# A change to a kernel

A Trainium2 kernel in raw Bass. Each change is traced through the code before it is run; then its result is given, and at the end why.

## The inputs

From the reference program:

~~~python
D_MODEL = 2048
BATCH = 1
SEQ = 256
DEPTH = 1
M_HEADS = 4
M_HEAD_DIM = 256
M_WIDTH = M_HEADS * M_HEAD_DIM
M_CHUNK = 64
M_CONV = 4
A_HEADS = 8
A_HEAD_DIM = 128
A_WIDTH = A_HEADS * A_HEAD_DIM
MOBA_BLOCK = 256
MOBA_TOPK = 3
Q_CHUNK = 16
REL_BUCKETS = 32
REL_MAX_DIST = 128
N_GROUPS = 4
EXP_PER_GROUP = 8
N_EXPERTS = N_GROUPS * EXP_PER_GROUP
TOP_K_IN_GROUP = 2
D_FF_EXPERT = 256
N_BRANCH = 2
RMS_EPS = 1e-6
LN_EPS = 1e-5
IN_COLS = 4 * M_WIDTH + 2 * M_HEADS + 3 * A_WIDTH + N_BRANCH * D_MODEL
kernel_name = 'hybrid_mlstm_moba_hmoe'
_drawn_inputs = setup_inputs
def setup_inputs(seed: int = 0) -> dict:
    key = jax.random.key(seed)
    ks = jax.random.split(key, 20)
    f32 = jnp.float32
    def nrm(k, shape, scale):
        return jax.random.normal(k, shape, f32) * scale
    i_bias = nrm(ks[4], (DEPTH, M_HEADS), 0.1)
    f_bias = jnp.linspace(3.0, 6.0, M_HEADS, dtype=f32)[None, :] + nrm(ks[5], (DEPTH, M_HEADS), 0.1)
    return {
        'x': nrm(ks[0], (BATCH, SEQ, D_MODEL), 1.0),
        'norm1_g': 1.0 + nrm(ks[1], (DEPTH, D_MODEL), 0.02),
        'w_in': nrm(ks[2], (DEPTH, D_MODEL, IN_COLS), D_MODEL ** -0.5),
        'conv_w': nrm(ks[3], (DEPTH, M_CONV, 2 * M_WIDTH), M_CONV ** -0.5),
        'if_bias': jnp.concatenate([i_bias, f_bias], axis=-1),
        'mnorm_g': 1.0 + nrm(ks[6], (DEPTH, M_WIDTH), 0.02),
        'w_branch_m': nrm(ks[7], (DEPTH, M_WIDTH, D_MODEL), M_WIDTH ** -0.5),
        'w_branch_a': nrm(ks[8], (DEPTH, A_WIDTH, D_MODEL), A_WIDTH ** -0.5),
        'w_out': nrm(ks[9], (DEPTH, D_MODEL, D_MODEL), D_MODEL ** -0.5),
        'rel_bias': nrm(ks[10], (REL_BUCKETS, A_HEADS), 0.5),
        'norm2_g': 1.0 + nrm(ks[11], (DEPTH, D_MODEL), 0.02),
        'w_grp': nrm(ks[12], (DEPTH, D_MODEL, N_GROUPS), D_MODEL ** -0.5),
        'b_grp': nrm(ks[13], (DEPTH, N_GROUPS), 0.01),
        'w_exp': nrm(ks[14], (DEPTH, D_MODEL, N_EXPERTS), D_MODEL ** -0.5),
        'b_exp': nrm(ks[15], (DEPTH, N_EXPERTS), 0.01),
        'w1': nrm(ks[16], (DEPTH, N_EXPERTS, D_MODEL, D_FF_EXPERT), D_MODEL ** -0.5),
        'w3': nrm(ks[17], (DEPTH, N_EXPERTS, D_MODEL, D_FF_EXPERT), D_MODEL ** -0.5),
        'w2': nrm(ks[18], (DEPTH, N_EXPERTS, D_FF_EXPERT, D_MODEL), D_FF_EXPERT ** -0.5),
        'final_g': 1.0 + nrm(ks[19], (D_MODEL,), 0.02),
    }
def setup_inputs(seed=0):
    import zlib
    import numpy as np
    out = dict(_drawn_inputs(seed))
    spreads = {}
    factors = {'mnorm_g': 3.285, 'b_grp': 4.928, 'b_exp': 11.581, 'final_g': 8.509, 'norm2_g': 2.76}
    for name, (base, spread) in spreads.items():
        noise = np.random.default_rng([zlib.crc32(name.encode()), seed]).standard_normal(out[name].shape)
        drawn = base * np.exp(spread * noise) if base else spread * noise
        out[name] = __import__('jax').numpy.asarray(drawn.astype(out[name].dtype))
    for name, factor in factors.items():
        out[name] = (out[name] * factor).astype(out[name].dtype)
    return out
~~~

## The kernel

This version passes the check below. Parts that the changes do not touch are left out, as marked.

~~~python
from contextlib import ExitStack, contextmanager
import numpy as np
import concourse.bass as bass
from concourse import mybir
F32 = mybir.dt.float32
F32R = mybir.dt.float32r
I32 = mybir.dt.int32
ALU = mybir.AluOpType
ACT = mybir.ActivationFunctionType
AX = mybir.AxisListType
ds = bass.ds
P = 128
T = 256
TT = T // P
D = 2048
DC = D // P
M_HEADS, M_DIM = 4, 256
M_WIDTH = M_HEADS * M_DIM
A_HEADS, A_DIM = 8, 128
A_WIDTH = A_HEADS * A_DIM
CONV = 4
BUCKETS, MAX_DIST = 32, 128
GROUPS, PER_GROUP = 4, 8
EXPERTS = GROUPS * PER_GROUP
FF = 256
FC = FF // P
RMS_EPS, LN_EPS = 1e-6, 1e-5
MASKED = -1e30
COL_QK, COL_V, COL_O = 0, 2 * M_WIDTH, 3 * M_WIDTH
COL_IF = 4 * M_WIDTH
COL_QA = COL_IF + 2 * M_HEADS
COL_KA, COL_VA = COL_QA + A_WIDTH, COL_QA + 2 * A_WIDTH
COL_GATES = COL_VA + A_WIDTH
UNIT = 256
HALF_K = DC // 2
RAW = 4
PAIR_HALVES = 4
UNITS_QK = 2 * M_WIDTH // UNIT
UNITS_QKA = 2 * A_WIDTH // UNIT
UNITS_VO = 2 * M_WIDTH // UNIT
UNITS_VA = A_WIDTH // UNIT
UNITS_GATES = 2 * D // UNIT
UNITS_BRANCH = D // UNIT
UNITS_OUT = D // UNIT
UNIT_QKA = UNITS_QK
UNIT_VO = UNIT_QKA + UNITS_QKA
UNIT_VA = UNIT_VO + UNITS_VO
UNIT_GATES = UNIT_VA + UNITS_VA
UNIT_BRANCH = UNIT_GATES + UNITS_GATES
UNIT_OUT = UNIT_BRANCH + UNITS_BRANCH
UNITS = UNIT_OUT + UNITS_OUT
HALVES = 2 * UNITS
SLOTS = 64
PAIRS = 2 * T
CHUNKS = T // SLOTS
GROUPS_OUT = TT * D // 512
REV = 384
G1_ROW, CONV_ROW, MN_ROW = 0, DC, DC + CONV * DC
G2_ROW = MN_ROW + M_WIDTH // P
PARAM_ROWS = G2_ROW + DC
def bucket_onehot():
    n = np.arange(T)
    half = BUCKETS // 2
    large = half + (np.log(np.maximum(n, 1).astype(np.float32) / half)
                    / np.log(MAX_DIST / half) * (BUCKETS - half)).astype(np.int32)
    bucket = np.where(n < half, n, np.minimum(large, BUCKETS - 1))[::-1]
    return (np.arange(BUCKETS)[:, None] == bucket[None, :]).astype(np.float32)
class Steps:
    def __init__(self, eng, sem):
        self.eng, self.sem, self.n, self.loops = eng, sem, 0, []
    def done(self, ins):
        ins.then_inc(self.sem, 1)
        self.n += 1
        value = self.n
        for i, per in self.loops:
            value = i * per + value
        self.eng.wait_ge(self.sem, value)
    @contextmanager
    def loop(self, start, end, per):
        entered = self.n
        with self.eng.Fori(start, end) as i:
            self.n -= start * per
            self.loops.append((i, per))
            yield i
            self.loops.pop()
            assert self.n == entered - start * per + per, (self.n - entered + start * per, per)
        self.n = entered + (end - start) * per
def layer(nc, x, norm1_g, w_in, conv_w, if_bias, mnorm_g, w_branch_m, w_branch_a, w_out, rel_bias,
          norm2_g, w_grp, b_grp, w_exp, b_exp, w1, w3, w2, final_g, onehot, out):
    ctx = ExitStack()
    with ctx:
        place = {"at": 2048, "end": 229 * 1000}
        def sb(name, shape, dt=F32, at=None):
            size = int(np.prod(shape[1:])) * 4
            where = place["at"] if at is None else at
            if at is None:
                place["at"] += (size + 31) // 32 * 32
            assert where + size <= place["end"], (name, where + size)
            return nc.alloc_sbuf_tensor_at(name, shape, dt, offset=where)
        def sem(name):
            return ctx.enter_context(nc.semaphore(name))
        KB = 1024
        AT_TOK = place["at"]
        AT_ACT = AT_TOK + 24 * KB
        AT_WRAW = AT_ACT + 32 * KB
        AT_WSPLIT = AT_WRAW + 32 * KB
        AT_GATES = AT_WSPLIT + 32 * KB
        AT_QK = AT_GATES + 32 * KB
        AT_SMALL = AT_QK + 32 * KB
# ... lines 110 to 128 left out
        ident = sb("ident", [P, P])
# ... lines 130 to 132 left out
        before = sb("before", [P, P])
# ... lines 134 to 139 left out
        AT_PHASE = place["at"]
        pick = sb("pick", [M_HEADS, M_HEADS, P])
# ... lines 142 to 148 left out
        aaT = negMT = sb("row_by_head", [M_HEADS, T])
        negM = sb("negM", [P, TT, M_HEADS])
# ... lines 151 to 154 left out
        AT_CONV = place["at"]
# ... lines 156 to 161 left out
        AT_EARLY = AT_CONV + 20 * KB
# ... lines 163 to 196 left out
        AT_SEL = place["at"]
# ... lines 198 to 206 left out
        ps = ctx.enter_context(nc.psum_tensor("ps", [P, 8, 512], F32))
        rev_dram = nc.dram_tensor("rev_dram", (A_HEADS, REV), F32, kind="Internal").ap()
# ... lines 209 to 211 left out
        rounded, split, used, acc_free = sem("rounded"), sem("split"), sem("used"), sem("acc_free")
# ... lines 213 to 224 left out
        aa_turned, aaT_ready, aa_spread, negM_ready, negM_turned, negMT_ready, mt_ready, expm_ready = (
            sem(n) for n in ("aa_turned", "aaT_ready", "aa_spread", "negM_ready", "negM_turned",
                             "negMT_ready", "mt_ready", "expm_ready"))
# ... lines 228 to 266 left out
        def group_place(g):
            return g % 4 // 2, g // 4 * 2 + g % 2
        def halves_sum(bank):
            return bank.rearrange("p (a n) -> p n a", a=2)
        def by_most(eng, experts):
            eng.wait_ge(tab_ready, 1)
            most = eng.value_load(most_i[0:1, 0:1], min_val=0, max_val=T)
            with eng.If(most < SLOTS + 1):
                experts(1)
            with eng.Else():
                experts(CHUNKS)
            eng.end_ifs()
        @contextmanager
        def passes(eng, chunks, steps=None, per=0):
            if chunks == 1:
                yield 0
            elif steps is None:
                with eng.Fori(0, chunks) as c:
                    yield c
            else:
                with steps.loop(0, chunks, per) as c:
                    yield c
# ... lines 289 to 294 left out
            def load(slot, src, half):
                if half is not None:
                    sp.wait_ge(split, half + (1 - RAW))
                sp.dma_start(wraw[:, slot], src).then_inc(raw_loaded[slot], 16)
            def pair(col, half):
                for q in range(PAIR_HALVES):
                    load(q, win_v[:, q % 2, :, ds(col + (q // 2) * UNIT, UNIT)],
                         None if half is None else half + q)
            def pairs(start, units, col, unit):
                with sp.Fori(start, units // 2) as i:
                    pair(i * (2 * UNIT) + col, i * PAIR_HALVES + 2 * unit)
# ... lines 306 to 323 left out
            def load_hidden(b, e):
                sp.dma_start(w13[b][:, 0], w1_v[:, e]).then_inc(w13_loaded[b], 16)
                sp.dma_start(w13[b][:, 1], w3_v[:, e]).then_inc(w13_loaded[b], 16)
            def load_rows(slot, e_of):
                for h in range(2):
                    cols = slice(h * (D // 2), (h + 1) * (D // 2))
                    for b in range(2):
                        sp.dma_start(w2s[b][:, slot, :, cols],
                                     w2_v[:, e_of(b), :, cols]).then_inc(w2_loaded[slot][h], 16)
# ... lines 333 to 340 left out
                def next_hidden(i):
                    for b in range(2):
                        sp.wait_ge(h_summed, i * (2 * chunks) + (2 * chunks + b))
                        load_hidden(b, ds(i * 2 + (b + 2), 1))
# ... lines 345 to 361 left out
        def _(pool):
            steps = Steps(pool, pool_s)
            for primed in (silu_done, hm_turned, ha_summed, br_lo, y_sum, y_ready, x2_ready, h_summed, mix_turned, hid_turned,
                           hid_ready, hidT_ready, mixT_ready, y_summed, ys_ready, scattered, added):
                pool.sem_inc(primed, 1)
            for m in (ident, flip, before, mask_ts, mask_st, pick):
                last = pool.memset(m[:], 0.0)
            pool.memset(upto[:], 1.0)
            pool.memset(power[:], -0.5)
            steps.done(pool.memset(ones[:], 1.0))
            def choose(m, keep, fill, base, pattern, mult):
                return pool.affine_select(out=m[:], in_=m[:], compare_op=keep, fill=fill, base=base,
                                          pattern=pattern, channel_multiplier=mult)
            choose(ident, ALU.not_equal, 1.0, 0, [[-1, P]], 1)
            choose(flip, ALU.not_equal, 1.0, -(P - 1), [[1, P]], 1)
            choose(upto, ALU.is_ge, 0.0, 0, [[1, P]], -1)
            choose(before, ALU.is_ge, 1.0, 0, [[-1, P]], 1)
            choose(mask_ts, ALU.is_ge, MASKED, 0, [[-1, P]], 1)
            choose(mask_st, ALU.is_ge, MASKED, 0, [[1, P]], -1)
            choose(pick, ALU.not_equal, 1.0, 0, [[-1, M_HEADS], [0, P]], 1).then_inc(consts, 1)
            def root(col, n, turn):
                pool.wait_ge(root_go, turn)
                pool.tensor_tensor(stat[:, col:col + n], stat[:, col:col + n], power[:, 0:n], ALU.pow).then_inc(root_done, 1)
            root(2, TT, 1)
            pool.wait_ge(acc_free, UNIT_GATES)
            with steps.loop(0, M_HEADS, 1) as i:
                pool.wait_ge(hm_turned, i + 1)
                pool.wait_ge(ha_summed, i * 2 + 1)
                pool.tensor_copy(pick_now[:], pick[:, ds(i, 1)])
                pool.tensor_copy(qk_now[:, 0:4], qk[:, ds(i * 4, 4)])
                steps.done(pool.tensor_copy(qk_now[:, 4:8], qk[:, ds(i * 4 + 16, 4)]))
                q_now = qk_now[:, 4:8].rearrange("p (a k) t -> p a k t", k=2)[:, :, 0]
                pool.tensor_copy(v_now[:, 0], tok[:, 0, :, ds(i * M_DIM, M_DIM)])
                pool.tensor_scalar(q_now, q_now, float(A_DIM) ** -0.5, None, ALU.mult)
                pool.tensor_copy(v_now[:, 1], tok[:, 2, :, ds(i * M_DIM, M_DIM)]).then_inc(staged, 1)
                root(36, 2, i + 2)
            pool.wait_ge(x2_ready, UNITS_OUT + 1)
            pool.iota(iota_e[:], pattern=[[1, EXPERTS]], base=-SLOTS, channel_multiplier=0,
                      allow_small_or_imprecise_dtypes=True)
            pool.iota(iota_s[:], pattern=[[1, PAIRS]], base=0, channel_multiplier=0,
                      allow_small_or_imprecise_dtypes=True)
            pool.iota(iota_c[:], pattern=[[SLOTS, CHUNKS], [1, SLOTS]], base=0,
                      channel_multiplier=0, allow_small_or_imprecise_dtypes=True).then_inc(iotas, 1)
            root(22, TT, M_HEADS + 2)
            for t in range(TT):
                pool.wait_ge(h2hi_ready, t + 1)
                pool.tensor_tensor(h2lo[:, t], h2n[:, t], h2hi[:, t].bitcast(F32), ALU.subtract).then_inc(h2lo_ready, 1)
            root(42, TT, M_HEADS + 3)
        @block.scalar
        def _(act):
            steps = Steps(act, act_s)
            act.dma_start(param_rows[G1_ROW:CONV_ROW], norm1_g.rearrange("(r c) -> r c", c=P)).then_inc(par_loaded, 16)
# ... lines 414 to 426 left out
            def round_half(q, turn, half):
                act.wait_ge(raw_loaded[q % RAW], turn)
                if half is not None:
                    act.wait_ge(used, half - 1)
                act.activation(wsplit[:, q % 2, :, 0], wraw[:, q % RAW], ACT.Copy).then_inc(rounded, 1)
            def round_ahead(u, unit, i, last=False):
                for q in (2 * u + 2, 2 * u + 3):
                    round_half(q, i * 16 + (16 * (unit // 2 + q // RAW) + 16),
                               i * PAIR_HALVES + (2 * unit + q))
# ... lines 436 to 448 left out
            def round_one(unit, q, i):
                round_half(q, i * 16 + (16 * (unit // 2 + q // RAW) + 16), i * PAIR_HALVES + (2 * unit + q))
            def conv_sigmoid(u, n):
                act.wait_ge(conv_ready, n + 1)
                act.wait_ge(silu_done, n + 1)
                act.activation(csig[:], conv[:, u], ACT.Sigmoid).then_inc(conv_sig, 1)
            def conv_pair(i):
                for u in range(2):
# ... lines 457 to 460 left out
                    if not (isinstance(i, int) and i > 0 and u == 1):
                        round_one(0, 2 * u + 4, i)
                    act.wait_ge(acc_free, n + 1)
                    for b in range(2):
                        last = act.activation(conv[:, u, b], pre[:, b, 0:T], ACT.Copy,
# ... lines 466 to 477 left out
            for unit, units in ((UNIT_QKA, UNITS_QKA), (UNIT_VO, UNITS_VO)):
                with act.Fori(0, units // 2) as i:
                    for u in range(2):
                        round_ahead(u, unit, i)
            act.wait_ge(acc_free, UNIT_VA)
            act.activation(tok[:, 1], tok[:, 1], ACT.Sigmoid).then_inc(o_ready, 1)
            with act.Fori(0, UNITS_VA // 2) as i:
# ... lines 485 to 488 left out
            with act.Fori(0, M_HEADS) as i:
                def ahead(q):
                    round_half(q, i * 32 + (16 * (UNIT_GATES // 2 + q // RAW) + 16),
                               i * 8 + (2 * UNIT_GATES + q))
# ... lines 493 to 512 left out
                ahead(9)
                act.wait_ge(acc_free, i * 4 + (UNIT_GATES + 4))
                act.activation(gates[:, ds(i * 8, 8)], gates[:, ds(i * 8, 8)], ACT.Sigmoid).then_inc(gate_sig, 1)
            round_one(UNIT_BRANCH, 2, 0)
            def y_round(n):
                act.wait_ge(y_sum, n + 2)
                act.activation(act_split[:, ds(n * 2, 2), 0], bsum[:, 0], ACT.Copy).then_inc(y_hi, 1)
            def branch_pair(i):
                for u in range(2):
                    round_one(UNIT_BRANCH, 2 * u + 3, i)
                    if u == 1 or not isinstance(i, int):
                        y_round(i * 2 + (u - 1))
                    round_one(UNIT_BRANCH, 2 * u + 4, i)
# ... lines 526 to 533 left out
            def x2T_copy(u, n):
                act.wait_ge(x2_turned, n + 1)
                act.activation(x2T[:, u], ps[:, u], ACT.Copy).then_inc(x2T_ready, 1)
# ... lines 537 to 609 left out
        def _(pe):
            pe.wait_ge(consts, 1)
            pe.wait_ge(par_loaded, 16 * 9)
            pe.transpose(ps[:, 7, 0:PARAM_ROWS], param_rows[:], ident[0:PARAM_ROWS, 0:PARAM_ROWS]).then_inc(param_turned, 1)
            pe.matmul(ps[0:A_HEADS, 6, 0:T], relb[:], onehot_s[:], start=True, stop=True).then_inc(rev_summed, 1)
            pe.wait_ge(param_ready, 1)
            pe.wait_ge(rev_ready, 1)
# ... lines 617 to 624 left out
            def channel_half(banks, q, first, last_half):
                w = wsplit[:, q % 2]
                for b in range(2):
                    for k in range(HALF_K):
                        a = act_of(q, k)
                        pe.matmul(banks[b], w[:, k, 0, b * P:(b + 1) * P], a, start=first and k == 0,
                                  stop=False)
                        last = pe.matmul(banks[b][:, 0:T], w[:, k, 1, b * P:(b + 1) * P], a[:, 0],
                                         start=False, stop=last_half and k == HALF_K - 1)
                last.then_inc(used, 1)
            def act_of(q, k):
                return act_split[:, (q % 2) * HALF_K + k]
            def token_half(banks, q, first, last_half, rows_half=None):
                rows_half = q % 2 if rows_half is None else rows_half
                w = wsplit[:, q % 2]
                for t in range(TT):
                    for k in range(HALF_K):
                        a = act_of(rows_half, k)
                        pe.matmul(banks[t], a[:, 0, t * P:(t + 1) * P], w[:, k], start=first and k == 0,
                                  stop=False)
                        last = pe.matmul(banks[t][:, 0:UNIT], a[:, 1, t * P:(t + 1) * P], w[:, k, 0],
                                         start=False, stop=last_half and k == HALF_K - 1)
                last.then_inc(used, 1)
            def half(kind, q, half_no, unit_no, bank=0):
                pe.wait_ge(split, half_no + 1)
                if q % 2 == 0 and unit_no is not None:
                    pe.wait_ge(acc_free, unit_no - 1)
                u = (q // 2) % 2
                kind([ps[:, bank + 2 * u], ps[:, bank + 2 * u + 1]], q, q % 2 == 0, q % 2 == 1)
            def stage_pair(kind, unit, i):
                for q in range(PAIR_HALVES):
                    half(kind, q, i * PAIR_HALVES + (2 * unit + q), i * 2 + (unit + q // 2))
            def stage(kind, unit, start, units):
                with pe.Fori(start, units // 2) as i:
                    stage_pair(kind, unit, i)
            for q in range(PAIR_HALVES):
                pe.wait_ge(bank_free, min(DC, (q + 1) * HALF_K))
                half(channel_half, q, q, None)
            stage(channel_half, 0, 1, UNITS_QK)
            pe.wait_ge(wif_ready, 1)
            for t in range(TT):
                out_if = ps[:, 4, t * 16:(t + 1) * 16]
                for k in range(DC):
                    pe.matmul(out_if, act_split[:, k, 0, t * P:(t + 1) * P], wif[:, k], start=k == 0, stop=False)
                    last = pe.matmul(out_if[:, 0:8], act_split[:, k, 1, t * P:(t + 1) * P], wif[:, k, 0],
                                     start=False, stop=k == DC - 1)
            last.then_inc(if_summed, 1)
            stage(channel_half, UNIT_QKA, 0, UNITS_QKA)
            pe.wait_ge(ls_ready, 1)
            pe.matmul(ps[:, 5, 0:4], upto[:], lst[:, 0], start=True, stop=True)
            pe.matmul(ps[:, 5, 4:8], ones[:], lst[:, 0], start=True, stop=False)
            pe.matmul(ps[:, 5, 4:8], upto[:], lst[:, 1], start=False, stop=True).then_inc(cum_summed, 1)
            stage(token_half, UNIT_VO, 0, UNITS_VO)
            pe.wait_ge(aa_ready, 1)
            for t in range(TT):
                last = pe.transpose(ps[0:M_HEADS, 6, t * P:(t + 1) * P], aa[:, t], ident[:])
            last.then_inc(aa_turned, 1)
            for i in range(UNITS_VA // 2):
                if i == 1:
                    pe.wait_ge(aaT_ready, 1)
                    for h in range(M_HEADS):
                        last = pe.matmul(ps[:, 4 + h // 2, (h % 2) * T:(h % 2 + 1) * T], pick[:, h], aaT[:],
                                         start=True, stop=True)
                    last.then_inc(aa_spread, 1)
                stage_pair(token_half, UNIT_VA, i)
            pe.wait_ge(negM_ready, 1)
            for t in range(TT):
                last = pe.transpose(ps[0:M_HEADS, 6, t * P:(t + 1) * P], negM[:, t], ident[:])
            last.then_inc(negM_turned, 1)
            pe.wait_ge(negMT_ready, 1)
            pe.wait_ge(flip_loaded, 16 * A_HEADS)
            with pe.Fori(0, M_HEADS) as i:
                def gate_half(q):
                    half(channel_half, q, i * 8 + (2 * UNIT_GATES + q), i * 4 + (UNIT_GATES + q // 2))
                gate_half(0)
                pe.wait_ge(staged, i + 1)
                pe.wait_ge(br_lo, i + 1)
                for a in range(2):
                    q_h, k_h, bias = qk_now[:, 4 + 2 * a], qk_now[:, 5 + 2 * a], bias_flipped[:, ds(i * 2 + a, 1)]
                    bank = ps[:, 4 + a]
                    pe.matmul(bank[:, 0:P], q_h[:, 0:P], k_h[:, 0:P], start=True, stop=False)
                    pe.matmul(bank[:, 0:P], flip[:], bias[:, 0, P:T], start=False, stop=True)
                    pe.matmul(bank[:, P:REV], q_h[:, P:T], k_h[:], start=True, stop=False)
                    pe.matmul(bank[:, P:REV], flip[:], bias[:, 0], start=False, stop=True).then_inc(logits, 1)
                for k in range(2):
                    pe.matmul(ps[:, 6, 0:T], qk_now[:, 2 + k, 0:P], qk_now[:, k], start=k == 0, stop=k == 1)
                for k in range(2):
                    pe.matmul(ps[:, 6, T:REV], qk_now[:, 2 + k, P:T], qk_now[:, k, P:T], start=k == 0, stop=k == 1)
                pe.matmul(ps[:, 7, 0:T], pick_now[:], negMT[:], start=True, stop=True).then_inc(scores, 1)
                for q in (1, 2, 3):
                    gate_half(q)
                for a in range(2):
                    pe.wait_ge(prob_ready, i * 2 + (a + 1))
                    for c in range(3):
                        last = pe.transpose(ps[:, 4 + a, c * P:(c + 1) * P], prob[:, a, c * P:(c + 1) * P], ident[:])
                    last.then_inc(prob_turned, 1)
                pe.wait_ge(scored_ready, i + 1)
                for t, parts in enumerate(([(0, 0)], [(1, 0), (2, 1)])):
                    for n, (c, s) in enumerate(parts):
                        s_t = scored[:, c * P:(c + 1) * P]
                        first, end = n == 0, n == len(parts) - 1
                        pe.matmul(ps[:, 6 + t, 0:M_DIM], s_t, v_now[:, 0, s], start=first, stop=end)
                    for n, (c, s) in enumerate(parts):
                        s_t = scored[:, c * P:(c + 1) * P]
                        first, end = n == 0, n == len(parts) - 1
                        last = pe.matmul(ps[:, 6 + t, M_DIM:M_DIM + 1], s_t, ones[:, 0:1], start=first, stop=end)
                last.then_inc(num_summed, 1)
                gate_half(4)
                gate_half(5)
                for a in range(2):
                    pe.wait_ge(probT_ready, i * 2 + (a + 1))
                    v_h = v_now[:, 1, :, a * P:(a + 1) * P]
                    pe.matmul(ps[:, 4 + a, 0:T], v_h[:, 0], probT[:, a, 0:T], start=True, stop=False)
                    pe.matmul(ps[:, 4 + a, P:T], v_h[:, 1], probT[:, a, T:REV], start=False, stop=True).then_inc(ha_summed, 1)
                pe.wait_ge(hm_ready, i + 1)
                for c in range(2):
                    for t in range(TT):
                        last = pe.transpose(ps[:, 6, c * T + t * P:c * T + (t + 1) * P], hm[:, t, c * P:(c + 1) * P], ident[:])
                last.then_inc(hm_turned, 1)
                gate_half(6)
                gate_half(7)
            pe.wait_ge(br_lo, M_HEADS + 1)
            with pe.Fori(0, UNITS_BRANCH // 2) as i:
                for q in range(PAIR_HALVES):
                    pe.wait_ge(split, i * PAIR_HALVES + (2 * UNIT_BRANCH + q + 1))
                    if q % 2 == 0:
                        pe.wait_ge(acc_free, i * 2 + (UNIT_BRANCH + q // 2 - 1))
                    w = wsplit[:, q % 2]
                    for b in range(2):
# ... lines 754 to 762 left out
            def turn_x2(u, n):
                pe.wait_ge(x2_ready, n + 2)
                for c in range(2):
                    for t in range(TT):
                        last = pe.transpose(ps[:, u, c * T + t * P:c * T + (t + 1) * P],
                                            x2u[:, u, t, c * P:(c + 1) * P], ident[:])
                last.then_inc(x2_turned, 1)
            def route(i, u):
                pe.wait_ge(x2T_ready, i * 2 + (u + 1))
                for t in range(TT):
                    for c in range(2):
                        last = pe.matmul(ps[:, 2 + u, ds(i * (TT * n_r) + t * n_r, n_r)], x2T[:, u, c, t * P:(t + 1) * P],
                                         wrt[:, ds(i * 4 + (2 * u + c), 1)].rearrange("p c n -> p (c n)"),
                                         start=c == 0, stop=c == 1)
                return last
            def out_pair(i):
                for u in range(2):
                    half(token_half, 2 * u, i * PAIR_HALVES + (2 * UNIT_OUT + 2 * u), i * 2 + (UNIT_OUT + u), bank=4)
                    route(i - 1, u)
                    half(token_half, 2 * u + 1, i * PAIR_HALVES + (2 * UNIT_OUT + 2 * u + 1), None, bank=4)
                    turn_x2(1 - u, i * 2 + (u - 1))
            pe.wait_ge(acc_free, UNIT_OUT - 1)
            for q in range(PAIR_HALVES):
                if q == 2:
# ... lines 787 to 802 left out
            pe.matmul(ps[:, 1, 64:96], ones[:], mk[:, 0], start=True, stop=False)
            pe.matmul(ps[:, 1, 64:96], ones[:], mk[:, 1], start=False, stop=True).then_inc(rank_summed, 1)
            pe.wait_ge(sel_ready, 1)
            pe.wait_ge(h2lo_ready, TT)
# ... lines 807 to 815 left out
            def hidden(i, s, b):
                pe.wait_ge(xe_ready, s * 2 + (b + 1))
                pe.wait_ge(w13_loaded[b], i * 32 + 32)
                pe.wait_ge(hid_ready, s * 2 + (b + 1))
                for k in range(DC):
                    for f in range(FC):
                        last = pe.matmul(
                            ps[f * SLOTS:(f + 1) * SLOTS, 0, 0:2 * P].rearrange("p (w f) -> p w f", w=2),
                            xe[:, b, k], w13[b][:, :, k, f * P:(f + 1) * P], start=k == 0, stop=k == DC - 1)
                last.then_inc(h_summed, 1)
            def turn(s, b):
                pe.wait_ge(hidT_ready, s * 2 + (b + 1))
                if b == 0:
                    pe.wait_ge(mixT_ready, s + 1)
                if b == 1:
                    pe.wait_ge(mix_ready, s + 1)
                    for t in range(TT):
                        last = pe.transpose(ps[:, 1, P + t * P:P + (t + 1) * P], mix[:, t], ident[:])
                    last.then_inc(mix_turned, 1)
                pe.wait_ge(hid_ready, s * 2 + (b + 2))
                pe.transpose(ps[:, 1, 0:P], hid[:], ident[:]).then_inc(hid_turned, 1)
            def rows(turn, s, slot):
                pe.wait_ge(hidT_ready, s * 2 + 3)
# ... lines 839 to 850 left out
            def scatter(s, groups):
                for g in groups:
                    if g % 4 == 0:
                        pe.wait_ge(ys_ready, s * 2 + (g // 4 + 2))
                        pe.wait_ge(mixT_ready, s + 2)
                    pe.wait_ge(added, s * GROUPS_OUT + max(1, g))
                    t, n = group_place(g)
                    pe.matmul(ps[:, 6 + g % 2], mixT[:, t * P:(t + 1) * P],
                              ys[:, n * 512:(n + 1) * 512], start=True, stop=True).then_inc(scattered, 1)
            def experts(chunks):
                if chunks > 1:
# ... lines 862 to 876 left out
                def pair(i, turns, slot):
                    hidden(i, i, 0)
                    scatter(i - 1, (0, 1, 2))
                    turn(i, 0)
                    hidden(i, i, 1)
                    scatter(i - 1, (3, 4, 5))
                    turn(i, 1)
                    scatter(i - 1, (6, 7))
                    rows(turns, i, slot)
# ... lines 886 to 892 left out
        def _(dve):
            steps = Steps(dve, dve_s)
            def split_half(q, half_no):
                dve.wait_ge(rounded, half_no + 1)
                dve.tensor_tensor(wsplit[:, q % 2, :, 1], wraw[:, q % RAW], wsplit[:, q % 2, :, 0].bitcast(F32),
                                  ALU.subtract).then_inc(split, 1)
            def split_ahead(u, unit, i):
                for q in (2 * u + 2, 2 * u + 3):
                    split_half(q, i * PAIR_HALVES + (2 * unit + q))
            def sum_halves(outs, banks):
                for o, bank in zip(outs, banks):
                    last = dve.tensor_reduce(o, halves_sum(bank), AX.X, ALU.add)
                last.then_inc(acc_free, 1)
            def rms(col, out_col, n, turn):
                dve.tensor_scalar(stat[:, out_col:out_col + n], stat[:, col:col + n], 1.0 / D, RMS_EPS,
                                  ALU.mult, ALU.add).then_inc(root_go, 1)
                dve.wait_ge(root_done, turn)
# ... lines 910 to 913 left out
            for t in range(TT):
                dve.tensor_scalar(xin[:, t], xin[:, t], stat[:, 2 + t:3 + t], None, ALU.mult).then_inc(normed, 1)
            dve.wait_ge(param_turned, 1)
            dve.tensor_copy(params[:], ps[:, 7, 0:PARAM_ROWS]).then_inc(param_ready, 1)
# ... lines 918 to 929 left out
            def split_one(unit, q, i):
                split_half(q, i * PAIR_HALVES + (2 * unit + q))
            def silu_conv(i, u):
                dve.wait_ge(conv_sig, i * 2 + (u + 1))
                to = (i % 2) * 8 + (i // 2) * 2 + 4 * u
                dve.tensor_tensor(qk[:, ds(to, 2)], conv[:, u], csig[:], ALU.mult).then_inc(silu_done, 1)
            def conv_pair(i, steps):
                for u in range(2):
# ... lines 938 to 947 left out
                    dve.wait_ge(first_tap, n + 1)
                    dve.wait_ge(acc_free, n + 1)
                    for j in range(1, CONV):
                        for b in range(2):
# ... lines 952 to 966 left out
            dve.scalar_tensor_tensor(lsg[:], ifg[:, :, M_HEADS:], -1.0, ifg[:, :, M_HEADS:], ALU.mult,
                                     ALU.max).then_inc(absf_ready, 1)
            dve.tensor_scalar(lst[:], ifg[:, :, M_HEADS:], 0.0, None, ALU.min)
            dve.wait_ge(expf_ready, 1)
            dve.tensor_scalar(lsg[:], lsg[:], 1.0, None, ALU.add).then_inc(onef_ready, 1)
            dve.wait_ge(lnf_ready, 1)
            dve.tensor_tensor(lst[:], lst[:], lsg[:], ALU.subtract).then_inc(ls_ready, 1)
            with dve.Fori(0, UNITS_QKA // 2) as i:
                for u in range(2):
                    split_ahead(u, UNIT_QKA, i)
                    dve.wait_ge(used, i * PAIR_HALVES + (2 * UNIT_QKA + 2 * u + 2))
                    sum_halves([qk[:, ds((i % 2) * 8 + i // 2 + (16 + 4 * u + 2 * b), 1)].rearrange("p a t -> p (a t)")
                                for b in range(2)],
                               [ps[:, 2 * u + b] for b in range(2)])
            dve.wait_ge(cum_summed, 1)
            steps.done(dve.tensor_copy(cum[:], ps[:, 5, 0:8].rearrange("p (t h) -> p t h", t=TT)))
            dve.tensor_tensor(aa[:], ifg[:, :, 0:M_HEADS], cum[:], ALU.subtract).then_inc(aa_ready, 1)
            tok_f = tok[:].rearrange("p k t n -> p (k t n)")
            def token_unit(unit, i, u, start):
                split_ahead(u, unit, i)
                dve.wait_ge(used, i * PAIR_HALVES + (2 * unit + 2 * u + 2))
                sum_halves([tok_f[:, ds(start + (t * M_WIDTH + u * UNIT), UNIT)] for t in range(TT)],
                           [ps[:, 2 * u + t] for t in range(TT)])
            with dve.Fori(0, UNITS_VO // 2) as i:
                for u in range(2):
                    token_unit(UNIT_VO, i, u, (i // 2) * (TT * M_WIDTH) + (i % 2) * (2 * UNIT))
            dve.wait_ge(aa_turned, 1)
            dve.tensor_copy(aaT[:], ps[0:M_HEADS, 6, 0:T]).then_inc(aaT_ready, 1)
            for u in range(2):
                token_unit(UNIT_VA, 0, u, 2 * TT * M_WIDTH)
            dve.wait_ge(aa_spread, 1)
            mask_2 = mask_ts[:].unsqueeze(1).to_broadcast([P, 2, P])
            for n in range(2):
                token_unit(UNIT_VA, 1, n, 2 * UNIT + 2 * TT * M_WIDTH)
                rows = ps[:, 4 + n].rearrange("p (h s) -> p h s", h=2)
                dve.tensor_tensor(prob[:, :, 0:P], rows[:, :, 0:P], mask_2, ALU.add)
                steps.done(dve.tensor_tensor(prob[:, :, P:T], rows[:, :, P:T], mask_2, ALU.add))
                dve.tensor_reduce(negM[:, 0, 2 * n:2 * n + 2], prob[:, :, 0:P], AX.X, ALU.max)
                dve.tensor_reduce(negM[:, 1, 2 * n:2 * n + 2], prob[:, :, P:T], AX.X, ALU.max)
                steps.done(dve.tensor_reduce(stat[:, 50:52], rows[:, :, 0:P], AX.X, ALU.max))
                steps.done(dve.tensor_tensor(negM[:, 1, 2 * n:2 * n + 2], negM[:, 1, 2 * n:2 * n + 2], stat[:, 50:52], ALU.max))
            dve.tensor_scalar(negM[:], negM[:], 0.0, -1.0, ALU.max, ALU.mult).then_inc(negM_ready, 1)
            dve.wait_ge(negM_ready, 1)
            dve.tensor_tensor(expm[:], cum[:], negM[:], ALU.subtract).then_inc(mt_ready, 1)
            dve.wait_ge(negM_turned, 1)
            dve.tensor_copy(negMT[:], ps[0:M_HEADS, 6, 0:T]).then_inc(negMT_ready, 1)
            dve.wait_ge(expm_ready, 1)
            dve.wait_ge(o_ready, 1)
            with steps.loop(0, M_HEADS, 9) as i:
                def ahead(q):
                    split_half(q, i * 8 + (2 * UNIT_GATES + q))
                def gate_sums(n):
                    dve.wait_ge(used, i * 8 + (2 * UNIT_GATES + 2 * n + 2))
                    sum_halves([gates[:, ds(i * 8 + (2 * n + b), 1)].rearrange("p a t -> p (a t)") for b in range(2)],
                               [ps[:, 2 * (n % 2) + b] for b in range(2)])
                ahead(2)
                dve.wait_ge(scores, i + 1)
                dve.scalar_tensor_tensor(decay[:, 0:P], ps[:, 7, 0:P], aa[:, 0, ds(i, 1)], mask_st[:], ALU.add, ALU.add)
                dve.tensor_scalar(decay[:, P:T], ps[:, 7, P:T], aa[:, 0, ds(i, 1)], None, ALU.add)
                dve.scalar_tensor_tensor(decay[:, T:REV], ps[:, 7, P:T], aa[:, 1, ds(i, 1)], mask_st[:],
                                         ALU.add, ALU.add).then_inc(decay_arg, 1)
                for a in range(2):
                    dve.wait_ge(logits, i * 2 + (a + 1))
                    dve.tensor_reduce(stat[:, 8 + 2 * a:9 + 2 * a], ps[:, 4 + a, 0:P], AX.X, ALU.max, negate=True)
                    dve.tensor_reduce(stat[:, 9 + 2 * a:10 + 2 * a], ps[:, 4 + a, P:REV], AX.X, ALU.max,
                                      negate=True).then_inc(negmax, 1)
                ahead(3)
                gate_sums(0)
                dve.wait_ge(decay_exp, i + 1)
                dve.scalar_tensor_tensor(scored[:], ps[:, 6, 0:REV], float(M_DIM) ** -0.5, decay[:],
                                         ALU.mult, ALU.mult).then_inc(scored_ready, 1)
                dve.wait_ge(prob_exp, i * 2 + 2)
                steps.done(dve.reciprocal(stat[:, 16:20], stat[:, 12:16]))
                for a in range(2):
                    dve.tensor_scalar(prob[:, a, 0:P], prob[:, a, 0:P], stat[:, 16 + 2 * a:17 + 2 * a], None, ALU.mult)
                    dve.tensor_scalar(prob[:, a, P:REV], prob[:, a, P:REV], stat[:, 17 + 2 * a:18 + 2 * a], None,
                                      ALU.mult).then_inc(prob_ready, 1)
                ahead(4)
# ... lines 1045 to 1098 left out
            def y_split(n):
                dve.wait_ge(y_hi, n + 1)
                to = act_split[:, ds(n * 2, 2)]
                dve.tensor_tensor(to[:, :, 1], bsum[:, 0], to[:, :, 0].bitcast(F32), ALU.subtract).then_inc(y_ready, 1)
            def branch_pair(i):
                for u in range(2):
# ... lines 1105 to 1109 left out
                    sum_halves([bsum[:, g, b] for g in range(2) for b in range(2)],
                               [ps[:, 4 * (1 - u) + 2 * g + b] for g in range(2) for b in range(2)])
                    dve.wait_ge(acc_free, i * 2 + (UNIT_BRANCH + u + 1))
                    if not (isinstance(i, int) and i > 0 and u == 1):
                        split_one(UNIT_BRANCH, 2 * u + 4, i)
# ... lines 1115 to 1128 left out
            def out_sums(i, u):
# ... lines 1130 to 1135 left out
                sum_halves([osum[:, t] for t in range(TT)], [ps[:, 4 + 2 * u + t] for t in range(TT)])
                dve.wait_ge(acc_free, n + (UNIT_OUT + 1))
                if not (isinstance(i, int) and i == 0):
                    dve.wait_ge(x2T_ready, n - 1)
                dve.tensor_tensor(x2u[:, u], x2[:, :, ds(i * (2 * UNIT) + u * UNIT, UNIT)], osum[:],
                                  ALU.add).then_inc(x2_ready, 1)
            def out_pair(i):
                for u in range(2):
                    split_one(UNIT_OUT, 2 * u + 3, i)
                    if isinstance(i, int):
                        split_one(UNIT_OUT, 2 * u + 4, i)
                        out_sums(i, u)
                    else:
                        out_sums(i, u)
                        split_one(UNIT_OUT, 2 * u + 4, i)
# ... lines 1151 to 1161 left out
            def by_token(row, n):
                return sc[:, row].unsqueeze(2).to_broadcast([P, TT, n])
            def first_of(chosen, values, top, n):
                iota_n = iota_e[:, 0:n].unsqueeze(1).to_broadcast([P, TT, n])
                steps.done(dve.tensor_tensor(rt[:, 1, :, 0:n], values, by_token(top, n), ALU.is_ge))
                steps.done(dve.tensor_tensor(rt[:, 1, :, 0:n], rt[:, 1, :, 0:n], iota_n, ALU.mult))
                steps.done(dve.tensor_reduce(sc[:, FIRST], rt[:, 1, :, 0:n], AX.X, ALU.min))
                steps.done(dve.tensor_tensor(chosen, iota_n, by_token(FIRST, n), ALU.is_equal))
# ... lines 1170 to 1183 left out
            steps.done(dve.tensor_reduce(sc[:, GMAX], g_log, AX.X, ALU.max))
            dve.tensor_scalar(sc[:, GNEG], sc[:, GMAX], -1.0, None, ALU.mult).then_inc(gexp_go, 1)
            first_of(rt[:, 2, :, 0:GROUPS], g_log, GMAX, GROUPS)
            steps.done(dve.tensor_scalar(rt[:, 2, :, 0:GROUPS], rt[:, 2, :, 0:GROUPS], -MASKED, MASKED, ALU.mult, ALU.add))
# ... lines 1188 to 1236 left out
            for c in range(1, DC, 2):
                dve.wait_ge(xg_summed, c + 1)
                dve.tensor_scalar(xg[:, c, 0:PAIRS], ps[:, c % 8], g2T[:, c:c + 1], None, ALU.mult).then_inc(xg_dve, 1)
            dve.wait_ge(xg_act, DC // 2)
            dve.wait_ge(xg_dve, DC // 2)
# ... lines 1242 to 1255 left out
            def silu(s, b):
                dve.wait_ge(sg_ready, s * 2 + (b + 1))
                dve.wait_ge(hid_turned, s * 2 + (b + 1))
                steps_x.done(dve.tensor_tensor(hid[:], sg[:], ps[:, 0, 0:P], ALU.mult))
                dve.tensor_tensor(hid[:], hid[:], ps[:, 0, P:2 * P], ALU.mult).then_inc(hid_ready, 1)
            def add(s, groups):
                for g in groups:
                    dve.wait_ge(scattered, s * GROUPS_OUT + (g + 2))
                    dve.wait_ge(added, s * GROUPS_OUT + 1)
                    t, n = group_place(g)
                    cols = x2[:, t, n * 512:(n + 1) * 512]
                    dve.tensor_tensor(cols, cols, ps[:, 6 + g % 2], ALU.add).then_inc(added, 1)
# ... lines 1268 to 1295 left out
            def gained(chunks, g):
                if g == 0:
                    dve.wait_ge(fing_loaded, 16)
                dve.wait_ge(added, (EXPERTS // 2 * chunks - 1) * GROUPS_OUT + g + 2)
                t, n = group_place(g)
                cols = slice(n * 512, (n + 1) * 512)
                dve.tensor_tensor(x2g[:, t, cols], x2[:, t, cols], fin_g[:, cols], ALU.mult).then_inc(x2g_ready, 1)
# ... lines 1303 to 1308 left out
            for h in range(2):
                cols = slice(h * (D // 2), (h + 1) * (D // 2))
                dve.tensor_scalar(fin[:, 1, cols], x2g[:, 1, cols], stat[:, 43:44], None, ALU.mult).then_inc(out_ready[1], 1)
_INS = ["x", "norm1_g", "w_in", "conv_w", "if_bias", "mnorm_g", "w_branch_m", "w_branch_a", "w_out", "rel_bias",
        "norm2_g", "w_grp", "b_grp", "w_exp", "b_exp", "w1", "w3", "w2", "final_g"]
def kernel(**inputs):
# ... lines 1315 to 1320 left out
    for name in _INS + ["onehot"]:
# ... lines 1322 to 1325 left out
        args.append(nc.dram_tensor(f"in_{name}_dram", a.shape, _mybir.dt.from_np(a.dtype), kind="ExternalInput").ap())
    args.append(nc.dram_tensor("out_0_dram", (T, D), F32, kind="ExternalOutput").ap())
# ... lines 1328 to 1331 left out
~~~

## The check

Each version is built for the chip and then run in the instruction-level simulator with its race detector on. The run must end, and the outputs must be finite and agree with the reference within bounds. A version can fail by a data race, a semaphore race, a deadlock, NaN or inf, wrong values, a read of memory that it has not written, or a refusal by the build. The simulator fills memory that was never written with NaN and refuses most reads of bytes that still belong to an earlier tile.

## Change 1, to the kernel above

~~~diff
--- before.py
+++ after.py
@@ -383,7 +383,7 @@
                 pool.wait_ge(root_go, turn)
                 pool.tensor_tensor(stat[:, col:col + n], stat[:, col:col + n], power[:, 0:n], ALU.pow).then_inc(root_done, 1)
             root(2, TT, 1)
-            pool.wait_ge(acc_free, UNIT_GATES)
+            pool.wait_ge(acc_free, UNIT_VO)
             with steps.loop(0, M_HEADS, 1) as i:
                 pool.wait_ge(hm_turned, i + 1)
                 pool.wait_ge(ha_summed, i * 2 + 1)
@@ -391,8 +391,10 @@
                 pool.tensor_copy(qk_now[:, 0:4], qk[:, ds(i * 4, 4)])
                 steps.done(pool.tensor_copy(qk_now[:, 4:8], qk[:, ds(i * 4 + 16, 4)]))
                 q_now = qk_now[:, 4:8].rearrange("p (a k) t -> p a k t", k=2)[:, :, 0]
+                pool.tensor_scalar(q_now, q_now, float(A_DIM) ** -0.5, None, ALU.mult)
+                pool.wait_ge(acc_free, UNIT_VA)
                 pool.tensor_copy(v_now[:, 0], tok[:, 0, :, ds(i * M_DIM, M_DIM)])
-                pool.tensor_scalar(q_now, q_now, float(A_DIM) ** -0.5, None, ALU.mult)
+                pool.wait_ge(acc_free, UNIT_GATES)
                 pool.tensor_copy(v_now[:, 1], tok[:, 2, :, ds(i * M_DIM, M_DIM)]).then_inc(staged, 1)
                 root(36, 2, i + 2)
             pool.wait_ge(x2_ready, UNITS_OUT + 1)
@@ -674,24 +676,22 @@
             pe.matmul(ps[:, 5, 0:4], upto[:], lst[:, 0], start=True, stop=True)
             pe.matmul(ps[:, 5, 4:8], ones[:], lst[:, 0], start=True, stop=False)
             pe.matmul(ps[:, 5, 4:8], upto[:], lst[:, 1], start=False, stop=True).then_inc(cum_summed, 1)
-            stage(token_half, UNIT_VO, 0, UNITS_VO)
+            stage(token_half, UNIT_VO, 0, UNITS_VO - 2)
             pe.wait_ge(aa_ready, 1)
             for t in range(TT):
                 last = pe.transpose(ps[0:M_HEADS, 6, t * P:(t + 1) * P], aa[:, t], ident[:])
             last.then_inc(aa_turned, 1)
-            for i in range(UNITS_VA // 2):
-                if i == 1:
-                    pe.wait_ge(aaT_ready, 1)
-                    for h in range(M_HEADS):
-                        last = pe.matmul(ps[:, 4 + h // 2, (h % 2) * T:(h % 2 + 1) * T], pick[:, h], aaT[:],
-                                         start=True, stop=True)
-                    last.then_inc(aa_spread, 1)
-                stage_pair(token_half, UNIT_VA, i)
+            stage_pair(token_half, UNIT_VO, UNITS_VO // 2 - 1)
+            pe.wait_ge(aaT_ready, 1)
+            for h in range(M_HEADS):
+                last = pe.matmul(ps[:, 4 + h // 2, (h % 2) * T:(h % 2 + 1) * T], pick[:, h], aaT[:],
+                                 start=True, stop=True)
+            last.then_inc(aa_spread, 1)
+            stage(token_half, UNIT_VA, 0, UNITS_VA)
             pe.wait_ge(negM_ready, 1)
             for t in range(TT):
                 last = pe.transpose(ps[0:M_HEADS, 6, t * P:(t + 1) * P], negM[:, t], ident[:])
             last.then_inc(negM_turned, 1)
-            pe.wait_ge(negMT_ready, 1)
             pe.wait_ge(flip_loaded, 16 * A_HEADS)
             with pe.Fori(0, M_HEADS) as i:
                 def gate_half(q):
@@ -710,6 +710,7 @@
                     pe.matmul(ps[:, 6, 0:T], qk_now[:, 2 + k, 0:P], qk_now[:, k], start=k == 0, stop=k == 1)
                 for k in range(2):
                     pe.matmul(ps[:, 6, T:REV], qk_now[:, 2 + k, P:T], qk_now[:, k, P:T], start=k == 0, stop=k == 1)
+                pe.wait_ge(negMT_ready, 1)
                 pe.matmul(ps[:, 7, 0:T], pick_now[:], negMT[:], start=True, stop=True).then_inc(scores, 1)
                 for q in (1, 2, 3):
                     gate_half(q)
@@ -987,17 +988,19 @@
                 dve.wait_ge(used, i * PAIR_HALVES + (2 * unit + 2 * u + 2))
                 sum_halves([tok_f[:, ds(start + (t * M_WIDTH + u * UNIT), UNIT)] for t in range(TT)],
                            [ps[:, 2 * u + t] for t in range(TT)])
-            with dve.Fori(0, UNITS_VO // 2) as i:
+            def vo_pair(i):
                 for u in range(2):
                     token_unit(UNIT_VO, i, u, (i // 2) * (TT * M_WIDTH) + (i % 2) * (2 * UNIT))
+            with dve.Fori(0, UNITS_VO // 2 - 1) as i:
+                vo_pair(i)
             dve.wait_ge(aa_turned, 1)
             dve.tensor_copy(aaT[:], ps[0:M_HEADS, 6, 0:T]).then_inc(aaT_ready, 1)
-            for u in range(2):
-                token_unit(UNIT_VA, 0, u, 2 * TT * M_WIDTH)
+            vo_pair(UNITS_VO // 2 - 1)
+            token_unit(UNIT_VA, 0, 0, 2 * TT * M_WIDTH)
             dve.wait_ge(aa_spread, 1)
             mask_2 = mask_ts[:].unsqueeze(1).to_broadcast([P, 2, P])
             for n in range(2):
-                token_unit(UNIT_VA, 1, n, 2 * UNIT + 2 * TT * M_WIDTH)
+                token_unit(UNIT_VA, n, 1 - n, n * 2 * UNIT + 2 * TT * M_WIDTH)
                 rows = ps[:, 4 + n].rearrange("p (h s) -> p h s", h=2)
                 dve.tensor_tensor(prob[:, :, 0:P], rows[:, :, 0:P], mask_2, ALU.add)
                 steps.done(dve.tensor_tensor(prob[:, :, P:T], rows[:, :, P:T], mask_2, ALU.add))
@@ -1008,6 +1011,7 @@
             dve.tensor_scalar(negM[:], negM[:], 0.0, -1.0, ALU.max, ALU.mult).then_inc(negM_ready, 1)
             dve.wait_ge(negM_ready, 1)
             dve.tensor_tensor(expm[:], cum[:], negM[:], ALU.subtract).then_inc(mt_ready, 1)
+            token_unit(UNIT_VA, 1, 1, 2 * UNIT + 2 * TT * M_WIDTH)
             dve.wait_ge(negM_turned, 1)
             dve.tensor_copy(negMT[:], ps[0:M_HEADS, 6, 0:T]).then_inc(negMT_ready, 1)
             dve.wait_ge(expm_ready, 1)
~~~

### Trace

1. Hunks in order.
- Pool: the wait before the head loop drops from `acc_free` UNIT_GATES to UNIT_VO. Inside the loop the `q_now` scaling moves ahead of the `v_now` copies, with waits on UNIT_VA and UNIT_GATES before those copies. Buffers: qk, qk_now, tok, v_now.
- PE: the VO stage runs three pairs, then the aa transposes (bank 6), the fourth pair, the `aaT` spread (banks 4, 5), then all of VA.
- PE: `pe.wait_ge(negMT_ready, 1)` leaves its place before the head loop.
- PE: the same wait reappears inside the loop, just before the bank 7 matmul.
- DVE: `vo_pair` is split 3 + 1 around the `aaT` copy; one VA unit goes before the mask work and two inside it.
- DVE: unit VA(1,1) now follows `mt_ready`, ahead of the `negMT` copy.

2. Constants. UNITS_QK = UNITS_QKA = UNITS_VO = 8, UNITS_VA = 4, so UNIT_QKA = 8, UNIT_VO = 16, UNIT_VA = 24, UNIT_GATES = 28. Halves are twice that: VO 32..47, VA 48..55, gates from 56.

3. Pool, first hunk. Does `acc_free` ≥ 16 cover the bytes of `qk`? The key and query rows for attention are written by `sum_halves`, whose second reduce increments `acc_free`, for units 8..15. The mLSTM rows are written by `silu_conv` on the DVE, in a phase that precedes the QKA loop in the DVE's queue; part of `conv_pair` is left out, so its exact tail is not judged. `tok[:, 0]` is filled by VO units 16..19, under the wait for 24; `tok[:, 2]` is filled by VA units 24..27, under the wait for 28. Every read of `tok` keeps a covering wait. On trips 1 to 3 the three values are already passed and cost nothing.

4. Is the scaled `q_now` complete when `staged` fires? The copy into `qk_now[:, 4:8]` ends in `steps.done`, which waits. The scaling works in place on the same partitions. `staged` sits on a later Pool copy over the same 128 partitions; each core finishes its share of the scaling before its share of that copy, and the instruction completes only when all eight cores have. That closes. The placements of `qk_now` and `v_now` are in left-out lines, so whether an older buffer shares those bytes cannot be judged.

5. PE VO stage. `stage(..., UNITS_VO - 2)` gives i = 0, 1, 2, halves 32..43. The tail pair has i = 3: halves 44..47, waiting `acc_free` ≥ 3*2 + 16 - 1 = 21 and then 22. On the DVE, pair 2 with u = 1 splits q = 4, 5, which are halves 44 and 45. The DVE then waits `aa_turned`; PE issues those transposes after half 43, needing only `aa_ready`, which was signalled before VO. No cycle.

6. The spread. PE waits `aaT_ready` after half 47. The DVE copies `aaT` before `vo_pair(3)`, so it has signalled. Banks 4 and 5: the reads of `cum` in bank 5 precede `aa_ready`, which PE waited on. The gate logits in bank 4 feed `ifg`, used before `aa`. The DVE reads `rows` only after `aa_spread`. Token units use banks 0..3 alone. This closes.

7. VA against the DVE's new order. Units run VA(0,0); n = 0 gives `token_unit(UNIT_VA, 0, 1, 0 + ...)`; n = 1 gives `(1, 0)` at offset 512; then (1,1). Offsets match the old ones. Unit (1,0) splits halves 54 and 55, so PE can finish VA before (1,1) begins. PE's last unit, 27, waits `acc_free` ≥ 26, given by VA(0,1) at n = 0. Then PE waits `negM_ready`, signalled before (1,1). Unit (1,1) splits halves 56 and 57 and waits `used` ≥ 4 + 48 + 4 = 56, which PE reaches. ACT's VA lines are partly left out; in the old order DVE unit (1,1) needed those roundings before `mt_ready`, so an earlier `mt_ready` adds no new cycle.

8. The head loop, first trip, without the old `negMT_ready` barrier. What did that barrier protect? PE's negM transposes write `ps[0:M_HEADS, 6, t * P:(t + 1) * P]`, and the DVE reads them with `dve.tensor_copy(negMT[:], ps[0:M_HEADS, 6, 0:T])`, which increments `negMT_ready`. So it guarded two things: the bytes of `negMT`, and bank 6 itself.

9. The bytes of `negMT` stay guarded: the new wait stands before `pe.matmul(ps[:, 7, 0:T], pick_now[:], negMT[:] ...`. Bank 6 is another matter. Ahead of that wait come `pe.matmul(ps[:, 6, 0:T], qk_now[:, 2 + k, 0:P], qk_now[:, k], ...)` for k = 0, 1, and the two writes of `ps[:, 6, T:REV]`. The first pair covers partitions 0..127, columns 0..255, including the exact 4 x 256 elements that the DVE copy reads.

10. Does any other wait order that copy before these matmuls? On trip 0 the PE waits are:
- `gate_half(0)`: `split` ≥ 57 and `acc_free` ≥ 27. Both come from DVE instructions at or before unit (1,1).
- `staged` ≥ 1: Pool's final copy waits `acc_free` ≥ 28, the increment of unit (1,1). That unit stands before the `negMT` copy in the DVE queue.
- `br_lo` ≥ 1: met by the value Pool primed.

Every one of these points to a DVE instruction earlier than the copy. `negM_ready` is earlier than the copy too.

11. Banks 4 and 5 under the same test: the DVE's last reads of `rows` end in `steps.done` before `negM_ready`, which PE has waited on. They are safe; only bank 6 is exposed. Bank 7 follows the moved wait.

12. Could timing hide it? In practice `negM_turned` fires early and Pool's copies take time, so the DVE copy may well finish first. That is a schedule, not an order: PE, Pool and DVE are independent, and the Trainium skill's PSUM page requires a TensorE write and a VectorE access in one bank and quadrant to be kept apart by a semaphore. On trips 1 to 3 the wait is already met and no `negMT` copy follows, so trip 0 carries the fault.

13. Weighing. Indices, counts and the deadlock chains close. The remaining fault is the DVE read of bank 6 for `negMT` against PE's first score matmuls in bank 6, left unordered because the wait moved below those matmuls. Values may come out right, but a race detector that follows semaphores should report this pair. The forecast is a data race on PSUM bank 6.

Verdict before the run: it fails with a data race (chance of passing: 5 in 100).

### Result

The version failed with a data race.

~~~text
PsumBankConflict: PSUM bank conflict (core 0): PE WRITE(ps) and the earlier DVE READ(ps) both use PSUM bank 6, partitions 0-31, and nothing orders them: the earlier instruction is DVE instruction #218 and engine PE is only synchronized with DVE instructions through #217.
Prior Instruction I-5109 : DVE TensorCopy wait:S[negM_turned]>=1 out=[dt.float32@row_by_head_88_set:[[256, 4], [1, 256]]] in=[dt.float32@ps_set+3072:[[4096, 4], [1, 256]]]  update:S[negMT_ready]++1
Current Instruction I-2725 :  PE Matmult out=[dt.float32@ps_set+3072:[[4096, 128], [1, 256]]] in=[dt.float32@qk_now_95_set:[[2048, 128], [1, 256]], dt.float32@qk_now_95_set+512:[[2048, 128], [1, 128]]] start_tensor_calc=True stop_tensor_calc=False tile_size=(128, 128) tile_position=(0, 0) 
~~~

## Trying a fix

Step 9 found this: PE's write to bank 6, partitions 0-31, is the first score matmul; DVE instruction #218 is the `negMT` copy, and PE is synchronized only through #217. `negMT_ready` must be awaited before that matmul; waiting there keeps `gate_half(0)` and the logits ahead of it.

~~~diff
--- before.py
+++ after.py
@@ -707,9 +707,9 @@
                     pe.matmul(bank[:, P:REV], q_h[:, P:T], k_h[:], start=True, stop=False)
                     pe.matmul(bank[:, P:REV], flip[:], bias[:, 0], start=False, stop=True).then_inc(logits, 1)
+                pe.wait_ge(negMT_ready, 1)
                 for k in range(2):
                     pe.matmul(ps[:, 6, 0:T], qk_now[:, 2 + k, 0:P], qk_now[:, k], start=k == 0, stop=k == 1)
                 for k in range(2):
                     pe.matmul(ps[:, 6, T:REV], qk_now[:, 2 + k, P:T], qk_now[:, k, P:T], start=k == 0, stop=k == 1)
-                pe.wait_ge(negMT_ready, 1)
                 pe.matmul(ps[:, 7, 0:T], pick_now[:], negMT[:], start=True, stop=True).then_inc(scores, 1)
                 for q in (1, 2, 3):
~~~

The wait now orders the bank 6 copy before all score matmuls and still precedes the bank 7 read of `negMT`. No deadlock follows: the copy needs `negM_turned` and unit VA(1,1), whose `used` count of 56 PE has reached before the head loop. Banks 4 and 5 are covered by `negM_ready`. The remaining risk is a buffer in left-out lines that shares bytes with `qk_now` or `v_now`, now written earlier. Chance of passing: 87 in 100.

The patched version passed the check.

The run confirms that the wait, placed ahead of the bank 6 score matmuls, removes the reported conflict and ends without a deadlock; the patched version was not run on a chip. It cures the fault. It gives up the overlap of the four bank 6 matmuls with the `negMT` copy on the first trip. The wait's old place before the head loop would also serve, but would hold back `gate_half(0)` and the logits too.

## Why change 1 failed

The rule is the Trainium skill's PSUM page: a TensorE write and a VectorE access to one bank and quadrant must be kept apart by a semaphore, whichever bytes they touch. Before the change, `pe.wait_ge(negMT_ready, 1)` ahead of the head loop did so for every score matmul. A run on a chip could go wrong: that page gives `PSUM_COLLISION` and wrong data when the two overlap, and a matmul finishing first would overwrite the values.

The trace in hindsight. The forecast before the first run was right, by the right cause; steps 8 to 10 decided it. One sentence of step 10 says too much: not every listed wait points to a DVE instruction, since `br_lo` is met by the value that Pool primed. The conclusion stands.

Step 3 left the tail of `conv_pair` unjudged, step 4 the placement of `qk_now` and `v_now`, and step 7 leaned on partly left-out ACT lines. The patched version keeps those changed lines, and the simulator's check raises nothing there; on the chip that settles nothing. Step 12's guess that the copy may well finish first says nothing of a chip, where it was not run.

To carry over. When a semaphore wait is moved later past matmuls, check whether it also guarded the PSUM bank and quadrants that the signalling instruction accesses, not only the buffer it fills, and test the writes that now precede it against that bank and those quadrants.
